# A change to a kernel

A Trainium2 kernel in Tile. Each change is traced through the code before it is run; then its result is given, and at the end why.

## The inputs

From the reference program:

~~~python
D_MODEL = 1024
BATCH = 1
SEQ = 256
DEPTH = 1
HEAD_DIM = 64
GRID_W = 64
NA_HEADS = 8
NA_WIN_ROWS = 8
NA_WIN_COLS = 16
NA_QCOL_BLOCK = 16
NA_KCOL_BLOCK = NA_QCOL_BLOCK + NA_WIN_COLS
DIL_CONFIGS = ((128, 1), (512, 4), (2048, 16))
DIL_HEADS_PER_GROUP = 4
DIL_N_GROUPS = len(DIL_CONFIGS)
DIL_QBLOCK = 64
ROT_DIM = HEAD_DIM // 4
ROPE_THETA = 500000.0
NA_WIDTH = NA_HEADS * HEAD_DIM
DIL_WIDTH = DIL_N_GROUPS * DIL_HEADS_PER_GROUP * HEAD_DIM
DIL_OUT_WIDTH = DIL_HEADS_PER_GROUP * HEAD_DIM
IN_WIDTH = 3 * NA_WIDTH + 3 * DIL_WIDTH + 2 * D_MODEL
PEER_HEADS = 8
PEER_NKEYS = 128
PEER_NEXPERTS = PEER_NKEYS * PEER_NKEYS
PEER_QDIM = 256
PEER_TOPK = 16
PEER_CHUNK = 256
PLE_DIM = 256
RMS_EPS = 1e-6
CHUNK = 64
Q_BLOCK = 128
MIX_WIDTH = D_MODEL
POOL_WIDTH = MIX_WIDTH // 2
POOL_WINDOWS = (2, 4, 8, 16)
POOL_GROUPS = len(POOL_WINDOWS)
POOL_GROUP_DIM = POOL_WIDTH // POOL_GROUPS
ATTN_WIDTH = MIX_WIDTH - POOL_WIDTH
DIFF_HEAD_DIM = 64
D_FF = 2816
EPS = 1e-6
def setup_inputs(seed=0):
    out = dict(first_inputs(seed))
    for name, value in second_inputs(seed + 1).items():
        if name != "x":
            out[name + "_2"] = value
    return out
def setup_inputs(seed=0):
    import zlib
    import numpy as np
    out = dict(_drawn_inputs(seed))
    spreads = {}
    factors = {'qk_norm_na': 3.072,
     'qk_norm_dil': 3.832,
     'norm_ple': 5.058,
     'lambda_q1_2': 2.919,
     'conv_b_2': 5.147,
     'pool_scale_2': 2.752,
     'attn_norm_g_2': 3.005,
     'norm_ffn_g_2': 3.534}
    for name, (base, spread) in spreads.items():
        noise = np.random.default_rng([zlib.crc32(name.encode()), seed]).standard_normal(out[name].shape)
        drawn = base * np.exp(spread * noise) if base else spread * noise
        out[name] = jnp.asarray(drawn.astype(out[name].dtype))
    for name, factor in factors.items():
        out[name] = (out[name] * factor).astype(out[name].dtype)
    return out
~~~

## The kernel

This version passes the check below. Parts that the changes do not touch are left out, as marked.

~~~python
from contextlib import ExitStack, contextmanager, nullcontext
import numpy as np
import concourse.bass as bass
import concourse.tile as tile
from concourse import mybir
from concourse._compat import with_exitstack
F32 = mybir.dt.float32
F32R = mybir.dt.float32r
F16 = mybir.dt.float16
BF = mybir.dt.bfloat16
I32 = mybir.dt.int32
U32 = mybir.dt.uint32
AF = mybir.ActivationFunctionType
OP = mybir.AluOpType
AX = mybir.AxisListType
PSUM = bass.MemoryType.PSUM
P = 128
S = 256
D = 1024
KD = D // P
EPS = 1e-6
NEG = -1.0e30
NKEY = 128
TOPK = 16
NROUTE = 48
NFIRST = 112
TAIL = 2
GGATE = 0
QSTEP = 2
USTEP = 1
STEPS = (2, 2, 2)
WIDTH = (2, 3)
MIX_ORDER = (4, 5, 6, 0, 1, 2, 3, 7)
GSCALE = 16384.0
NPAIR = 22
G_MIX, G_FFN, G_PLE, G_MIX2, G_FFN2 = 0, 8, 16, 24, 32
QK_NA, QK_DIL, P_SCALE, A_GAIN, CONV_W, CONV_B = 40, 42, 44, 48, 52, 184
N_SMALL = 228
C_ID, C_BONE, C_INVF = 0, 128, 256
N_CONST = 257
ROW = [TOPK // (r + 1) for r in range(TOPK)]
OFF = [sum(ROW[:r]) for r in range(TOPK)]
NCAND = sum(ROW)
class HL:
    def __init__(self, hi, lo):
        self.hi, self.lo = hi, lo
    def __getitem__(self, i):
        return HL(self.hi[i], self.lo[i])
class Stream:
    def __init__(self, ctx, tc, nc, units, raw_bufs=4, part_bufs=3):
        self.tc, self.nc, self.units = tc, nc, units
        self.raw_bufs, self.ahead = raw_bufs, part_bufs - 1
        self.raw_pool = ctx.enter_context(tc.tile_pool(name="wraw", bufs=raw_bufs))
        self.part_pool = ctx.enter_context(tc.tile_pool(name="wpart", bufs=part_bufs))
        self.raw, self.part = {}, {}
        self.loaded = self.split_to = self.used = 0
    def load(self, n):
        while self.loaded < min(n, len(self.units)):
            src = self.units[self.loaded]
            w = src.shape[1]
            r = self.raw_pool.tile([P, 1024], F32, name="wr", tag="wr")
            self.nc.sync.dma_start(r[:, :w], src)
            self.raw[self.loaded] = (r, w)
            self.loaded += 1
    def split(self, n):
        while self.split_to < min(n, len(self.units)):
            i = self.split_to
            self.load(i + 1)
            r, w = self.raw.pop(i)
            hi = self.part_pool.tile([P, 1024], F32R, name="wh", tag="wh")
            lo = self.part_pool.tile([P, 1024], F32R, name="wl", tag="wl")
            self.last = [self.nc.scalar.activation(hi[:, :w], r[:, :w], AF.Copy).ins,
                         self.nc.vector.tensor_tensor(lo[:, :w], r[:, :w], hi[:, :w].bitcast(F32), op=OP.subtract).ins]
            self.part[i] = HL(hi, lo)
            self.split_to += 1
            self.load(self.split_to + self.raw_bufs)
    @contextmanager
    def first(self):
        with self.tc.issue_after(self.last[0]), self.tc.issue_after(self.last[1]):
            yield
    def get(self, ahead=None):
        i = self.used
        self.split(i + 1 + (self.ahead if ahead is None else ahead))
        self.used += 1
        return self.part.pop(i)
class Background:
    def __init__(self, stream):
        self.stream = stream
        self.jobs = []
        self.width = 1
    def add(self, gen):
        self.jobs.append(gen)
    def step(self, n=1):
        for _ in range(n):
            done = []
            for job in self.jobs[:self.width]:
                try:
                    with self.stream.first():
                        next(job)
                except StopIteration:
                    done.append(job)
            self.jobs = [j for j in self.jobs if j not in done]
    def drain(self):
        while self.jobs:
            self.step()
def run(gen):
    for _ in gen:
        pass
@with_exitstack
def block_kernel(ctx, tc, nc, a, out, dbg=None):
    TT, TS, STT, ACT = nc.vector.tensor_tensor, nc.vector.tensor_scalar, nc.vector.scalar_tensor_tensor, nc.scalar.activation
    MM = nc.tensor.matmul
    def debug(name, ap):
        if dbg is not None and name in dbg:
            nc.sync.dma_start(dbg[name], ap)
    cst = ctx.enter_context(tc.tile_pool(name="cst", bufs=1))
    keep = ctx.enter_context(tc.tile_pool(name="keep", bufs=1))
    pmm = ctx.enter_context(tc.tile_pool(name="pmm", bufs=2, space=PSUM))
    ptr = ctx.enter_context(tc.tile_pool(name="ptr", bufs=2, space=PSUM))
    nc.scalar.preload_act_table_set("natural_log_exp_and_others")
    x = keep.tile([P, 2, D], F32, name="x")
    ident = cst.tile([P, P], F32, name="ident")
    nc.scalar.dma_start(ident, a["con"][:, :P])
    for n in range(2):
        for t in range(2):
            c = slice(n * 512, (n + 1) * 512)
            nc.sync.dma_start(x[:, t, c], a["x"][t][:, c])
    small = cst.tile([P, N_SMALL], F32, name="small")
    nc.scalar.dma_start(small, a["small"])
    eps = cst.tile([P, 1], F32, name="eps")
    nc.vector.memset(eps, EPS)
    ones = cst.tile([P, P], F32, name="ones")
    nc.vector.memset(ones, 1.0)
    mhalf = cst.tile([P, 2], F32, name="mhalf")
    nc.vector.memset(mhalf, -0.5)
    identb = cst.tile([P, P], BF, name="identb")
    nc.vector.tensor_copy(identb, ident)
    order = []
    order += [a["w_v"][i] for i in range(10)]
    order += [a["w_q"][i] for i in range(20)]
    order += [a["w_g"][i] for i in range(16)]
    order += [a["w_br"][0]]
    for i in range(KD):
        if i + 1 < KD:
            order.append(a["w_br"][i + 1])
        if i < KD - TAIL:
            order.append(a["w_out"][i])
    order += [a["w_out"][i] for i in range(KD - TAIL, KD)]
    order += [a["w_query"][i] for i in range(16)]
    order += [a["u"][i] for i in range(NKEY)]
    order += [a["v"][i] for i in range(NKEY)]
    order += [a["w_ple"][i] for i in range(2)]
    order += [a["w_ple_gate"][i] for i in range(KD)]
    order += [a["w2_vp"][i] for i in range(4)]
    order += [a["w2_qk"][i] for i in range(8)]
    order += [a["w2_vp"][4 + i] for i in range(4)]
    order += [a["w_o"][k] for k in MIX_ORDER]
    for g in range(NPAIR):
        order += [a["w_up"][g], a["w_up"][NPAIR + g]]
        if 0 < g < NPAIR - TAIL + 1:
            order.append(a["w_down"][g - 1])
    order += [a["w_down"][g] for g in range(NPAIR - TAIL, NPAIR)]
    st = Stream(ctx, tc, nc, order, raw_bufs=4, part_bufs=3)
    st.load(4)
    bg = Background(st)
    hT = HL(keep.tile([P, KD, S], F32R, name="h_hi"), keep.tile([P, KD, S], F32R, name="h_lo"))
    def mm3(o, l, r, start, stop):
        MM(o, lhsT=l.hi, rhs=r.hi, start=start, stop=False)
        MM(o, lhsT=l.hi, rhs=r.lo, start=False, stop=False)
        MM(o, lhsT=l.lo, rhs=r.hi, start=False, stop=stop)
    def split(dst, src):
        ins = ACT(dst.hi, src, AF.Copy)
        TT(dst.lo, src, dst.hi.bitcast(F32), op=OP.subtract)
        return ins
    def even_odd(ap):
        return ap.rearrange("p (t n) -> p n t", t=2)
    def in_order(ap):
        return ap.rearrange("p (n t) -> p n t", t=2)
    def rms_rstd(pool):
        ss = pool.tile([P, 2, 2], F32, name="ss")
        rstd = pool.tile([P, 2], F32, name="rstd")
        junk = pool.tile([P, 512], F32, name="junk", bufs=1)
        for n in range(2):
            for t in range(2):
                ACT(junk, x[:, t, n * 512:(n + 1) * 512], AF.Square, scale=1.0 / 32, accum_out=ss[:, n, t:t + 1])
        STT(ss[:, 0, :], ss[:, 0, :], EPS, ss[:, 1, :], op0=OP.add, op1=OP.add)
        nc.gpsimd.tensor_tensor(rstd, ss[:, 0, :], mhalf, op=OP.pow)
        return rstd
    class Norm:
        def __init__(self, g0, ordered=False):
            self.g0, self.ordered, self.tiles = g0, ordered, {}
        def transposes(self, t, n):
            for k2 in (2 * n, 2 * n + 1):
                if k2 not in self.tiles:
                    self.tiles[k2] = ptr.tile([P, 2, S], F32, name="tr", tag="mm")
                for j in range(2):
                    k = 2 * k2 + j
                    nc.tensor.transpose(self.tiles[k2][:, j, t * P:(t + 1) * P], x[:, t, k * P:(k + 1) * P], ident)
        def evacuate(self, n):
            for k in range(4 * n, 4 * n + 4):
                g = small[:, self.g0 + k:self.g0 + k + 1]
                src, dst = self.tiles[k // 2][:, k % 2, :], hT[:, k, :]
                if self.ordered:
                    src, dst = even_odd(src), HL(in_order(dst.hi), in_order(dst.lo))
                ACT(dst.hi, src, AF.Identity, scale=g)
                STT(dst.lo, src, g, dst.hi.bitcast(F32), op0=OP.mult, op1=OP.subtract)
        def rest(self):
            self.transposes(1, 1)
            self.evacuate(1)
    def token_row(pool, rstd, ordered=False):
        dg = pool.tile([P, 2, P], F32, name="dg", bufs=1)
        for t in range(2):
            TS(dg[:, t, :], ident, rstd[:, t:t + 1], None, op0=OP.mult)
        p = ptr.tile([P, S], F32, name="row", tag="mm")
        MM(p, lhsT=ones, rhs=dg, start=True, stop=True)
        row = pool.tile([P, S], F32, name="row", bufs=1)
        if ordered:
            ACT(in_order(row), even_odd(p), AF.Copy)
        else:
            ACT(row, p, AF.Copy)
        return row
    def rescale(pool, row, dst, bufs=2):
        for k in range(0, KD, 2):
            r = pool.tile([P, 2, S], F32, name="rsc", bufs=bufs)
            TT(r, hT.hi[:, k:k + 2, :].bitcast(F32), hT.lo[:, k:k + 2, :].bitcast(F32), op=OP.add)
            TT(r, r, row[:, None, :].to_broadcast([P, 2, S]), op=OP.mult)
            split(dst[:, k:k + 2, :], r)
    def feature_unit(o, w, rhs, half=None):
        for k in range(KD):
            if k == KD // 2 and half is not None:
                half()
            mm3(o, w[:, k * P:(k + 1) * P], rhs[:, k, :], k == 0, k == KD - 1)
    def new_acc():
        return [pacc.tile([P, 512], F32, name=f"acc{i}") for i in range(4)]
    def token_unit(acc, w, lhs, k, first, last):
        for t in range(2):
            for n in range(2):
                mm3(acc[2 * t + n], lhs[:, k, t * P:(t + 1) * P], w[:, n * 512:(n + 1) * 512], first, last)
    def finish(acc, lhs_k, add, norm=None):
        ws = [st.get(2 - i) for i in range(len(lhs_k))]
        quarters = [(t, n) for n in range(2) for t in range(2)]
        for b, (t, n) in enumerate(quarters):
            for i, w in enumerate(ws):
                l, k = lhs_k[i]
                mm3(acc[2 * t + n], l[:, k, t * P:(t + 1) * P], w[:, n * 512:(n + 1) * 512], False, i == len(ws) - 1)
            add(t, n)
            if norm is not None and b:
                norm.transposes(*quarters[b - 1])
                if b == 2:
                    norm.evacuate(0)
    def token_stage(acc, lhs, ks, add, norm, first=None):
        for i, k in enumerate(ks[:-TAIL]):
            token_unit(acc, st.get(0 if first and not i else None), lhs, k, i == 0, False)
            if first and not i:
                first()
        finish(acc, [(lhs, k) for k in ks[-TAIL:]], add, norm)
    def add_to_x(acc):
        def add(t, n):
            c = slice(n * 512, (n + 1) * 512)
            TT(x[:, t, c], x[:, t, c], acc[2 * t + n], op=OP.add)
        return add
    with ExitStack() as ph:
        big = ph.enter_context(tc.tile_pool(name="b1", bufs=1))
# ... lines 264 to 270 left out
        bones = big.tile([P, P], F32, name="bones")
        nc.sync.dma_start(bones, a["con"][:, C_BONE:C_BONE + P])
        rot = big.tile([P, 2, S], F32, name="rot")
        nc.sync.dma_start(rot, a["rot"])
        mask = big.tile([P, 2, 512], BF, name="mask")
        with tc.tile_pool(name="mraw", bufs=1) as nr:
            mraw = nr.tile([P, 1024], F32, name="mraw")
            nc.sync.dma_start(mraw, a["dil_mask"])
            nc.vector.tensor_copy(mask.rearrange("p a b -> p (a b)"), mraw)
        wk = ph.enter_context(tc.tile_pool(name="w1", bufs=2))
        qkd = big.tile([P, 2, 6, S], F32, name="qkd")
        qka = big.tile([P, 2, 4, S], F32, name="qka")
        vv = big.tile([P, 2, 1280], F32, name="vv")
        gates = big.tile([P, 16, S], F32, name="gates")
        o_na = HL(big.tile([P, 4, S], F32R, name="ona_h"), big.tile([P, 4, S], F32R, name="ona_l"))
        o_dil = HL(big.tile([P, 2, S], F32R, name="odil_h"), big.tile([P, 2, S], F32R, name="odil_l"))
        banks = ExitStack()
        psc = banks.enter_context(tc.tile_pool(name="psc", bufs=2, space=PSUM))
        def head_norm(raw, sq, dst, g0, rope):
            ss = ptr.tile([P, 2, S], F32, name="tr", tag="mm")
            MM(ss, lhsT=bones, rhs=sq, start=True, stop=True)
            yield
            rs = wk.tile([P, 2, S], F32, name="rs")
            ACT(rs, ss, AF.Ln, scale=1.0 / 64, bias=eps)
            ACT(rs, rs, AF.Exp, scale=-0.5)
            qn = wk.tile([P, 2, S], F32, name="qn") if rope else dst
# ... lines 297 to 299 left out
            if rope:
                r2 = wk.tile([P, 2, S], F32, name="r2")
                nc.vector.stream_shuffle(r2, qn, [i + 8 if i < 8 else i - 8 if i < 16 else i for i in range(32)])
                TT(qn, qn, rot[:, 0:1, :].to_broadcast([P, 2, S]), op=OP.mult)
                TT(r2, r2, rot[:, 1:2, :].to_broadcast([P, 2, S]), op=OP.mult)
                TT(dst, qn, r2, op=OP.add)
        def scores():
            return psc.tile([P, 1024], F32, name="sc")
        def dilated(j):
            po, cj = 64 * (j % 2), j // 2
            row = slice(po, po + 64)
            sc = scores()
            for qt in range(2):
                q = slice(qt * P, (qt + 1) * P)
                o = sc[:, qt * 512:(qt + 1) * 512]
                MM(o, lhsT=identb, rhs=mask[:, qt, :], start=True, stop=False)
                MM(o[:, :S], lhsT=qkd[row, 0, cj, q], rhs=qkd[row, 1, cj, :], start=False, stop=False)
                for g in (1, 2):
                    MM(o[:, (g + 1) * P:(g + 2) * P], lhsT=qkd[row, 0, 2 * g + cj, q], rhs=qkd[row, 1, 2 * g + cj, q], start=False, stop=g == 2)
            yield
            mx = wk.tile([P, 8], F32, name="mx")
            nc.vector.tensor_reduce(mx[:, 0:2], sc.rearrange("p (a b) -> p a b", a=2), axis=AX.X, op=OP.max)
            TS(mx[:, 2:4], mx[:, 0:2], -0.125, None, op0=OP.mult)
            pr = wk.tile([P, 2, 512], F32, name="pr", tag="pr")
            for qt in range(2):
                ACT(pr[:, qt, :], sc[:, qt * 512:(qt + 1) * 512], AF.Exp, scale=0.125, bias=mx[:, 2 + qt:3 + qt], accum_out=mx[:, 4 + qt:5 + qt])
            nc.vector.reciprocal(mx[:, 6:8], mx[:, 4:6])
            for qt in range(2):
                TS(pr[:, qt, :], pr[:, qt, :], mx[:, 6 + qt:7 + qt], None, op0=OP.mult)
            yield
            pT = wk.tile([P, 4, S], F32, name="pT", tag="pT")
            for qt in range(2):
                p = ptr.tile([P, 4, P], F32, name="tr", tag="mm")
                for i in range(4):
                    nc.tensor.transpose(p[:, i, :], pr[:, qt, i * P:(i + 1) * P], ident)
                yield
                ACT(pT[:, :, qt * P:(qt + 1) * P], p, AF.Copy)
            pv = ptr.tile([P, S], F32, name="pv", tag="mm")
            c = 512 + j * 64
            for kt in range(2):
                MM(pv[row, :], lhsT=vv[:, kt, c:c + 64], rhs=pT[:, kt, :], start=kt == 0, stop=False)
            for g in (1, 2):
                for t in range(2):
                    q = slice(t * P, (t + 1) * P)
                    MM(pv[row, q], lhsT=vv[:, t, c + g * S:c + g * S + 64], rhs=pT[:, g + 1, q], start=False, stop=g == 2 and t == 1)
            yield
            split(HL(o_dil.hi[row, cj, :], o_dil.lo[row, cj, :]), pv[row, :])
        def neighbourhood(hp):
            bias = wk.tile([P, 4, S], F32, name="pr", tag="pr")
            nc.sync.dma_start(bias, a["na_bias"][hp])
            yield
            sc = scores()
            for i in range(4):
                hh, qt = divmod(i, 2)
                po = 64 * hh
                MM(sc[:, i * S:(i + 1) * S], lhsT=qka[po:po + 64, 0, hp, qt * P:(qt + 1) * P],
                   rhs=qka[po:po + 64, 1, hp, :], start=True, stop=True)
            yield
            pr = bias.rearrange("p a b -> p (a b)")
            STT(pr, sc, 0.125, pr, op0=OP.mult, op1=OP.add)
            mx = wk.tile([P, 12], F32, name="mxn")
            nc.vector.tensor_reduce(mx[:, 0:4], pr.rearrange("p (a b) -> p a b", a=4), axis=AX.X, op=OP.max, negate=True)
            for i in range(4):
                ACT(pr[:, i * S:(i + 1) * S], pr[:, i * S:(i + 1) * S], AF.Exp, bias=mx[:, i:i + 1], accum_out=mx[:, 4 + i:5 + i])
            nc.vector.reciprocal(mx[:, 8:12], mx[:, 4:8])
            for i in range(4):
                TS(pr[:, i * S:(i + 1) * S], pr[:, i * S:(i + 1) * S], mx[:, 8 + i:9 + i], None, op0=OP.mult)
            yield
            pT = wk.tile([P, 2, 2, S], F32, name="pTn", tag="pT")
            for hh in range(2):
                for qt in range(2):
                    p = ptr.tile([P, 2, P], F32, name="trn", tag="mm")
                    for kt in range(2):
                        c = (2 * hh + qt) * S + kt * P
                        nc.tensor.transpose(p[:, kt, :], pr[:, c:c + P], ident)
                    yield
                    ACT(pT[:, hh, :, qt * P:(qt + 1) * P], p, AF.Copy)
            pv = ptr.tile([P, S], F32, name="pvn", tag="mm")
            for hh in range(2):
# ... lines 379 to 381 left out
            yield
            neighbourhood.last = split(o_na[:, hp, :], pv)
        hP = mT = HL(big.tile([P, KD, S], F32R, name="hp_h"), big.tile([P, KD, S], F32R, name="hp_l"))
        for i in range(5):
            ps = pmm.tile([P, 2, S], F32, name="mm", tag="mm")
# ... lines 387 to 403 left out
        def heads(raw, sq, dst, g0, rope, jobs):
            yield from head_norm(raw, sq, dst, g0, rope)
            for job in jobs:
                bg.add(job)
        bg.width = WIDTH[0]
        late = ()
        for i in range(10):
            ps = pmm.tile([P, 2, S], F32, name="mm", tag="mm")
# ... lines 412 to 416 left out
            raw = wk.tile([P, 2, S], F32, name="raw", bufs=3)
            ACT(raw, ps, AF.Copy)
            sq = wk.tile([P, 2, S], F32, name="sq", bufs=3)
# ... lines 420 to 426 left out
        for i in range(8):
            ps = pmm.tile([P, 2, S], F32, name="mm", tag="mm")
# ... lines 429 to 437 left out
        pacc = banks.enter_context(tc.tile_pool(name="pacc", bufs=1, space=PSUM))
# ... lines 439 to 441 left out
        def branch(c):
            w = st.get()
            ps = pmm.tile([P, 2, S], F32, name="mm", tag="mm")
            for k in range(4):
                mm3(ps[:, 0, :], w[:, k * P:(k + 1) * P], o_na[:, k, :], k == 0, k == 3)
            for k in range(2):
                mm3(ps[:, 1, :], w[:, (4 + k) * P:(5 + k) * P], o_dil[:, k, :], k == 0, k == 1)
            m = wk.tile([P, 2, S], F32, name="mg")
            TT(m, ps, gates[:, c::8, :], op=OP.mult)
            ms = wk.tile([P, S], F32, name="ms")
            TT(ms, m[:, 0, :], m[:, 1, :], op=OP.add)
            split(mT[:, c, :], ms)
# ... lines 454 to 463 left out
    with ExitStack() as ph:
        big = ph.enter_context(tc.tile_pool(name="b2", bufs=1))
        wk = ph.enter_context(tc.tile_pool(name="w2", bufs=2))
        G = big.tile([P, NFIRST, S], F32, name="G")
        sel = big.tile([P, 4, S], F16, name="sel")
        iota4 = big.tile([P, NKEY, 4], F16, name="iota4")
# ... lines 470 to 472 left out
        def scratch(n, shape=None, dtype=F32):
            v = work[:, used[0]:used[0] + n]
            used[0] += n
            if dtype != F32:
                v = v.bitcast(dtype)
            if shape is not None:
                names = "abcd"[:len(shape)]
                v = v.rearrange(f"p ({' '.join(names)}) -> p {' '.join(names)}", **dict(zip(names, shape)))
            return v
        class Scratch:
            @staticmethod
            def tile(shape, dtype, name, bufs=1):
                return scratch(int(np.prod(shape[1:])), tuple(shape[1:]) if len(shape) > 2 else None, dtype)
# ... lines 486 to 504 left out
        sm = big.tile([P, 8], F32, name="sm")
# ... lines 506 to 509 left out
        nc.vector.tensor_copy(identh, ident)
        def top16(src, vals, idx):
            nc.vector.max(vals[:, 0:8], src)
            nc.vector.max_index(idx[:, 0:8], vals[:, 0:8], src)
            nc.vector.match_replace(src, vals[:, 0:8], src, -3.0e38)
            nc.vector.max(vals[:, 8:16], src)
            nc.vector.max_index(idx[:, 8:16], vals[:, 8:16], src)
        def lists(i):
            for t in range(2):
                for j in range(2):
                    yield
                    top16(sS[t][:, 2 * i + j, :], vs[t][:, i, j, :], ixs[t][:, i, j, :])
        def scores(i):
            p = ptr.tile([P, 2, 2, NKEY], F32, name="trs", tag="mm")
            for t in range(2):
                for j in range(2):
                    MM(p[:, t, j, :], lhsT=qT[:, 2 * i + j, t * P:(t + 1) * P], rhs=kT[:, j, :], start=True, stop=True)
            for t in range(2):
                ACT(sS[t][:, 2 * i:2 * i + 2, :], p[:, t], AF.Identity, scale=rstd[:, t:t + 1])
            bg.add(lists(i))
        normed = ExitStack()
        hp = normed.enter_context(tc.tile_pool(name="hp", bufs=1))
        hP = HL(hp.tile([P, KD, S], F32R, name="hp_h"), hp.tile([P, KD, S], F32R, name="hp_l"))
        bg.width = 1
        for i in range(8):
            ps = pmm.tile([P, 2, S], F32, name="mm", tag="mm")
            for j in range(2):
                bg.step(QSTEP)
                if i or j:
                    feature_unit(ps[:, j, :], st.get(), hT)
                else:
                    feature_unit(ps[:, j, :], st.get(0), hT, norm.rest)
                if i and not j:
                    scores(i - 1)
            if i == 0:
                rstd = rms_rstd(Scratch)
            ACT(qT[:, 2 * i:2 * i + 2, :], ps, AF.Copy)
            if i == 2:
                rescale(Scratch, token_row(Scratch, rstd), hP)
                assert used[0] <= 72 * S
        def tree(m, out):
            for n in (8, 4, 2):
                TT(m[:, :, :n], m[:, :, :n], m[:, :, n:2 * n], op=OP.add)
            TT(out, m[:, :, 0], m[:, :, 1], op=OP.add)
        def routing(t):
# ... lines 555 to 562 left out
            for h in range(8):
                top16(cand[:, h, :], sc[:, h, :], pos[:, h, :])
                yield
            TT(sc2, sc, sc[:, :, 0:1].to_broadcast([P, 8, TOPK]), op=OP.subtract)
            ACT(sc2, sc2, AF.Exp)
            nc.vector.tensor_reduce(sm, sc2, axis=AX.X, op=OP.add)
            nc.vector.reciprocal(sm, sm)
            TT(gate.rearrange("p k h -> p h k"), sc2, sm[:, :, None].to_broadcast([P, 8, TOPK]), op=OP.mult)
            fh = fx.rearrange("p a r h -> p h a r")
            nc.vector.tensor_copy(fh, ix)
            nc.vector.tensor_copy(posf.rearrange("p k h -> p h k"), pos)
            yield
            d1 = prod[:, 0, 0, :, :]
            TT(d1[:, 1:, :], fx[:, 0, 1:, :], fx[:, 0, :-1, :], op=OP.subtract)
            nc.vector.tensor_copy(fx[:, 0, 1:, :], d1[:, 1:, :])
            full = [P, TOPK, TOPK, 8]
            per_row = lambda r: r[:, :, None, :].to_broadcast(full)
# ... lines 580 to 586 left out
            tree(prod, ids)
            TT(r2, posf, ids[:, 1], op=OP.subtract)
            yield
            TT(reached, per_slot(r2), per_row(rows[:, 2]), op=OP.is_equal)
# ... lines 591 to 594 left out
            p = ptr.tile([P, 2, P], F16, name="tri", tag="mm")
            for i in range(2):
                nc.tensor.transpose(p[:, i, :], ids[:, i].rearrange("p k h -> p (k h)"), identh)
            pg = ptr.tile([P, P], F32, name="trr", tag="mm")
            nc.tensor.transpose(pg, gate.rearrange("p k h -> p (k h)"), ident)
            yield
            sl = slice(t * P, (t + 1) * P)
            ACT(sel[:, 0:2, sl], p, AF.Copy)
            ACT(sel[:, 2, sl], pg, AF.Copy, scale=GSCALE)
            STT(sel[:, 3, sl], pg, GSCALE, sel[:, 2, sl], op0=OP.mult, op1=OP.subtract)
        def gate_group(g, n):
            sl = slice(4 * g, 4 * g + 4)
            full = [P, 2, NKEY, 4]
            o = wk.tile([P, 4, NKEY, 4], F16, name="onehot", tag="act")
            TT(o[:, :2], iota4[:, None, :, :].to_broadcast(full), sel[:, 0:2, None, sl].to_broadcast(full), op=OP.is_equal)
            TT(o[:, 2:], o[:, 1:2].to_broadcast(full), sel[:, 2:4, None, sl].to_broadcast(full), op=OP.mult)
            p = ptr.tile([P, 4, NKEY], F32, name="trg", tag="mm")
# ... lines 612 to 614 left out
            gates = p.rearrange("p t e -> p e t")
            for part, lo, hi in ((G, 0, NFIRST), (G2, NFIRST, NKEY)):
                m = min(max(n, lo), hi)
                if m > lo:
                    STT(part[:, :m - lo, sl], gates[:, lo:m], 1.0 / GSCALE, part[:, :m - lo, sl], op0=OP.mult, op1=OP.mult)
                if m < hi:
                    ACT(part[:, m - lo:, sl], gates[:, m:hi], AF.Copy, scale=1.0 / GSCALE)
        def slot(i):
            return G[:, i, :] if i < NFIRST else G2[:, i - NFIRST, :]
        done = 0
        for i in range(NKEY):
            ps = pmm.tile([P, 2, S], F32, name="mm", tag="mm")
            feature_unit(ps[:, 0, :], st.get(), hP if i < 8 else hT)
            if i == 0:
                scores(7)
                for t in range(2):
                    bg.add(routing(t))
            if i == 2:
                for d, r in ((hT.hi, hP.hi), (hT.lo, hP.lo)):
                    ACT(d, r.bitcast(F32), AF.Copy)
            if i == 7:
                normed.close()
                G2 = ph.enter_context(tc.tile_pool(name="G2", bufs=1)).tile([P, NKEY - NFIRST, S], F32, name="G2")
            n = 4 * done
            if n:
                ge = wk.tile([P, S], F32, name="ge")
# ... lines 641 to 644 left out
            if i < NROUTE:
                bg.step(USTEP)
            else:
                bg.drain()
                goal = min(S // 4, (i + 1 - NROUTE) * (S // 4) // (NKEY - 3 - NROUTE))
                while done < goal:
                    with st.first() if GGATE else nullcontext():
                        gate_group(done, i + 1)
                    done += 1
        acc = new_acc()
        held = []
        for i in range(NKEY):
            if i % 2 == 0:
                av = wk.tile([P, 2, 2, S], F32R, name="av", tag="act")
                av = HL(av[:, 0], av[:, 1])
                split(av, G[:, i:i + 2, :] if i < NFIRST else G2[:, i - NFIRST:i + 2 - NFIRST, :])
            if i < NKEY - TAIL:
                token_unit(acc, st.get(), av, i % 2, i == 0, False)
            else:
                held.append((av, i % 2))
        norm = Norm(G_PLE)
        finish(acc, held, add_to_x(acc), norm)
        debug("x2", x)
    with ExitStack() as ph:
        big = ph.enter_context(tc.tile_pool(name="b3", bufs=1))
        wk = ph.enter_context(tc.tile_pool(name="w3", bufs=2))
        praw = big.tile([P, 2, S], F32, name="praw")
        nc.sync.dma_start(praw, a["p"])
        pT = HL(big.tile([P, 2, S], F32R, name="p_h"), big.tile([P, 2, S], F32R, name="p_l"))
        split(pT, praw)
        pp = big.tile([P, 4, 512], F32, name="pp")
        wp = [st.get(2), st.get(2)]
        for i in range(4):
            t, n = divmod(i, 2)
            ps = pmm.tile([P, 512], F32, name="pp", tag="mm")
            for k in range(2):
                mm3(ps, pT[:, k, t * P:(t + 1) * P], wp[k][:, n * 512:(n + 1) * 512], k == 0, k == 1)
            ACT(pp[:, i, :], ps, AF.Copy)
        acc = new_acc()
        sg = big.tile([P, 4, 512], F32, name="sg")
        rstd = None
        def begin():
            nonlocal rstd
            norm.rest()
            rstd = rms_rstd(wk)
        def add(t, n):
            i, c = 2 * t + n, slice(n * 512, (n + 1) * 512)
            ACT(sg[:, i, :], acc[i], AF.Sigmoid, scale=rstd[:, t:t + 1])
            TT(sg[:, i, :], sg[:, i, :], pp[:, i, :], op=OP.mult)
            TT(x[:, t, c], x[:, t, c], sg[:, i, :], op=OP.add)
        norm2 = Norm(G_MIX2, ordered=True)
        token_stage(acc, hT, range(KD), add, norm2, begin)
        banks.close()
        debug("x3", x)
    with ExitStack() as ph:
        big = ph.enter_context(tc.tile_pool(name="b4", bufs=1))
        wk = ph.enter_context(tc.tile_pool(name="w4", bufs=2))
        invf = big.tile([P, 1], F32, name="invf")
        nc.sync.dma_start(invf, a["con"][:, C_INVF:])
        posi = big.tile([P, S], I32, name="posi")
        nc.sync.dma_start(posi, a["positions"].partition_broadcast(P))
        ang = big.tile([P, S], F32, name="ang")
        nc.vector.tensor_copy(ang, posi)
        TS(ang, ang, invf, None, op0=OP.mult)
        rnd = big.tile([P, S], F32, name="rnd")
# ... lines 710 to 713 left out
        for bits in (3, 11, 19, None):
            c = rest if bits is None else np.floor(rest * 2.0 ** (bits + 2)) / 2.0 ** (bits + 2)
            rest -= c
            STT(ang, rnd, -float(np.float32(c)), ang, op0=OP.mult, op1=OP.add)
        trig = big.tile([P, 2, S], F32, name="trig")
        wrap = big.tile([P, S], F32, name="wrap")
# ... lines 720 to 726 left out
        lamr = big.tile([P, 4, 64], F32, name="lamr")
        nc.sync.dma_start(lamr, a["lam"].rearrange("a b -> (a b)").partition_broadcast(P))
        lam = big.tile([P, 4], F32, name="lam")
        lj = big.tile([P, 64], F32, name="lj")
# ... lines 731 to 733 left out
        lam_init = 0.8 - 0.6 * float(np.exp(-0.0))
        TT(lam[:, 2:3], lam[:, 0:1], lam[:, 1:2], op=OP.subtract)
        TS(lam[:, 3:4], lam[:, 2:3], lam_init, None, op0=OP.add)
        lamc = lam[:, 3:4]
        cm = big.tile([P, P], F32, name="cm")
        nc.sync.dma_start(cm, a["chunk_mask"])
        cmb = big.tile([P, P], BF, name="cmb")
        nc.vector.tensor_copy(cmb, cm)
        band = big.tile([P, 4, 2, S], F32, name="band")
        nc.sync.dma_start(band, a["band"])
        pw = big.tile([P, 4, P], F32, name="pw")
        nc.sync.dma_start(pw, a["pool_w"])
        qk = big.tile([P, 2, 4, S], F32, name="qk")
        vp = big.tile([P, 2, 2, 512], F32, name="vp")
        mix = HL(big.tile([P, KD, S], F32R, name="mx_h"), big.tile([P, KD, S], F32R, name="mx_l"))
        banks = ExitStack()
        psc = banks.enter_context(tc.tile_pool(name="psc", bufs=2, space=PSUM))
        def rope(raw, dst):
            r2 = wk.tile([P, 2, S], F32, name="r2")
            nc.vector.stream_shuffle(r2, raw, [i ^ 16 for i in range(32)])
            r1 = wk.tile([P, 2, S], F32, name="r1")
            TT(r1, raw, trig[:, 0:1, :].to_broadcast([P, 2, S]), op=OP.mult)
            TT(r2, r2, trig[:, 1:2, :].to_broadcast([P, 2, S]), op=OP.mult)
            TT(dst, r1, r2, op=OP.add)
        def differential(h):
            base = psc.tile([P, 2, 512], F32, name="sc")
            for qt in range(2):
                e = P * (qt + 1)
                sc = base[:, :, qt * P:qt * P + e]
                for n in range(2):
                    po = 64 * n
                    MM(sc[:, n, :], lhsT=qk[po:po + 64, 0, h, qt * P:(qt + 1) * P], rhs=qk[po:po + 64, 1, h, :e], start=True, stop=False)
                    MM(sc[:, n, e - P:], lhsT=identb, rhs=cmb, start=False, stop=True)
            yield
            attn = []
            for qt in range(2):
                e = P * (qt + 1)
                sc = base[:, :, qt * P:qt * P + e]
                mx = wk.tile([P, 8], F32, name="mxd")
                nc.vector.tensor_reduce(mx[:, 0:2], sc, axis=AX.X, op=OP.max)
                TS(mx[:, 2:4], mx[:, 0:2], -0.125, None, op0=OP.mult)
                pr = wk.tile([P, 2, e], F32, name=f"prd{qt}")
                for n in range(2):
                    ACT(pr[:, n, :], sc[:, n, :], AF.Exp, scale=0.125, bias=mx[:, 2 + n:3 + n], accum_out=mx[:, 4 + n:5 + n])
                nc.vector.reciprocal(mx[:, 6:8], mx[:, 4:6])
                TT(mx[:, 7:8], mx[:, 7:8], lamc, op=OP.mult)
                TS(pr[:, 1, :], pr[:, 1, :], mx[:, 7:8], None, op0=OP.mult)
                STT(pr[:, 0, :], pr[:, 0, :], mx[:, 6:7], pr[:, 1, :], op0=OP.mult, op1=OP.subtract)
                attn.append(pr)
            yield
            p = ptr.tile([P, 3, P], F32, name="tra", tag="mm")
            nc.tensor.transpose(p[:, 0, :], attn[0][:, 0, :], ident)
            for kt in range(2):
                nc.tensor.transpose(p[:, 1 + kt, :], attn[1][:, 0, kt * P:(kt + 1) * P], ident)
            yield
            aT = wk.tile([P, 3, P], F32, name="aT")
            ACT(aT, p, AF.Copy)
            yield
            po_ = ptr.tile([P, 2, P], F32, name="tro", tag="mm")
            hc = slice(h * P, (h + 1) * P)
            MM(po_[:, 0, :], lhsT=aT[:, 0, :], rhs=vp[:, 0, 0, hc], start=True, stop=True)
            for kt in range(2):
                MM(po_[:, 1, :], lhsT=aT[:, 1 + kt, :], rhs=vp[:, 0, kt, hc], start=kt == 0, stop=kt == 1)
            yield
            s2 = wk.tile([P, 4], F32, name="s2")
            on = wk.tile([P, 2, P], F32, name="on")
# ... lines 800 to 806 left out
            p = ptr.tile([P, S], F32, name="trx", tag="mm")
            for qt in range(2):
                nc.tensor.transpose(p[:, qt * P:(qt + 1) * P], on[:, qt, :], ident)
            yield
            of = wk.tile([P, S], F32, name="of")
            TS(even_odd(of), in_order(p), small[:, A_GAIN + h:A_GAIN + h + 1], 1.0 - lam_init, op0=OP.mult, op1=OP.mult)
            split(mix[:, 4 + h, :], of)
        def pooling(g):
            p = ptr.tile([P, S], F32, name="trp", tag="mm")
# ... lines 816 to 818 left out
            dT = wk.tile([P, S], F32, name="dT")
            ACT(dT, p, AF.Copy)
            yield
            p = ptr.tile([P, S], F32, name="trq", tag="mm")
            MM(p, lhsT=pw[:, g, :], rhs=dT, start=True, stop=True)
            yield
            of = wk.tile([P, S], F32, name="of")
            TS(of, p, small[:, P_SCALE + g:P_SCALE + g + 1], None, op0=OP.mult)
            split(mix[:, g, :], of)
        def token_block(which, c):
            nonlocal rstd
            ps = pmm.tile([P, 2, S], F32, name="mm", tag="mm")
# ... lines 831 to 844 left out
            if begins:
                row = token_row(wk, rms_rstd(wk), True)
                p = ptr.tile([P, 2, P], F32, name="trr", tag="mm")
                for t in range(2):
                    nc.tensor.transpose(p[:, t, :], row[:, t * P:(t + 1) * P], ident)
                rstd = wk.tile([P, 2], F32, name="rstdn")
# ... lines 851 to 857 left out
        for h in range(4):
            ps = pmm.tile([P, 2, S], F32, name="mm", tag="mm")
# ... lines 860 to 862 left out
            raw = wk.tile([P, 2, S], F32, name="raw", bufs=3)
# ... lines 864 to 875 left out
        pacc = banks.enter_context(tc.tile_pool(name="pacc", bufs=1, space=PSUM))
# ... lines 877 to 881 left out
    with ExitStack() as ph:
        big = ph.enter_context(tc.tile_pool(name="b5", bufs=1))
        wk = ph.enter_context(tc.tile_pool(name="w5", bufs=2))
        fg = big.tile([P, D], F32, name="fg")
# ... lines 886 to 888 left out
        held = []
        for g in range(NPAIR + 1):
            if g < NPAIR:
                ys, up = [], []
                for j in range(2):
                    ct = j * NPAIR + g
                    ps = (ptr if j else pmm).tile([P, 1, S], F32, name="up", tag="mm")
# ... lines 896 to 904 left out
                for j, (ps, taps, ct) in enumerate(up):
                    y = wk.tile([P, S], F32, name=f"y{j}")
                    u = wk.tile([P, S], F32, name=f"u{j}")
# ... lines 908 to 912 left out
                sl = wk.tile([P, S], F32, name="sl")
                ACT(sl, ys[0], AF.Silu)
                sm = wk.tile([P, S], F32, name="sm")
                TT(even_odd(sm), in_order(sl), in_order(ys[1]), op=OP.mult)
                cur = HL(wk.tile([P, 1, S], F32R, name="f_h", bufs=4), wk.tile([P, 1, S], F32R, name="f_l", bufs=4))
# ... lines 918 to 926 left out
        for t in range(2):
            y = wk.tile([P, D], F32, name="yo")
# ... lines 929 to 933 left out
EVEN_ODD = np.concatenate([np.arange(0, S, 2), np.arange(1, S, 2)])
ROPE = np.tile(np.concatenate([np.arange(16) + o for o in (0, 32, 16, 48)]), 2)
def _cols(w):
    k, n = w.shape
    return w.reshape(k // P, P, n // P, P).transpose(2, 1, 0, 3).reshape(n // P, P, k)
def _blocks(w):
    n = w.shape[1]
    return w.reshape(2, 4, P, n // S, S).transpose(3, 0, 2, 1, 4).reshape(n // S * 2, P, 4 * S)
def _per_partition(v):
    return np.asarray(v).reshape(-1, P).T
# ... lines 944 to 1002 left out
    con = np.zeros((P, N_CONST), np.float32)
# ... lines 1004 to 1014 left out
def kernel(**inputs):
    import concourse.bacc as bacc
    from concourse.bass_utils import run_bass_kernel_spmd
    arrays = _arrays(inputs)
    nc = bacc.Bacc("TRN2", target_bir_lowering=False, num_devices=1)
    a = {n: nc.dram_tensor(f"in_{n}_dram", v.shape, mybir.dt.from_np(v.dtype), kind="ExternalInput").ap() for n, v in arrays.items()}
    out = nc.dram_tensor("out_0_dram", (2, P, D), F32, kind="ExternalOutput").ap()
    with tile.TileContext(nc) as tc:
        block_kernel(tc, nc, a, out)
    r = run_bass_kernel_spmd(nc, [{f"in_{n}_dram": v for n, v in arrays.items()}], core_ids=[0])
    return r.results[0]["out_0_dram"].transpose(1, 0, 2).reshape(1, S, D)
~~~

## The check

Each version is built for the chip and then run in the instruction-level simulator with its race detector on. The run must end, and the outputs must be finite and agree with the reference within bounds. A version can fail by a data race, a semaphore race, a deadlock, NaN or inf, wrong values, a read of memory that it has not written, or a refusal by the build. The simulator fills memory that was never written with NaN and refuses most reads of bytes that still belong to an earlier tile. Tile gives a tile its slot at its first write; tiles of one tag take their slots in the order in which the code first writes them, while other ready work may be reordered; a deadlock over slots is found when the kernel is built.

## Change 1, to the kernel above

~~~diff
--- before.py
+++ after.py
@@ -25,6 +25,7 @@
 NROUTE = 48
 NFIRST = 112
 TAIL = 2
+WARM = 8
 GGATE = 0
 QSTEP = 2
 USTEP = 1
@@ -54,12 +55,15 @@
         self.part_pool = ctx.enter_context(tc.tile_pool(name="wpart", bufs=part_bufs))
         self.raw, self.part = {}, {}
         self.loaded = self.split_to = self.used = 0
+    def pieces(self, i, w):
+        return [slice(0, w)] if i else [slice(0, w // 2), slice(w // 2, w)]
     def load(self, n):
         while self.loaded < min(n, len(self.units)):
             src = self.units[self.loaded]
             w = src.shape[1]
             r = self.raw_pool.tile([P, 1024], F32, name="wr", tag="wr")
-            self.nc.sync.dma_start(r[:, :w], src)
+            for c in self.pieces(self.loaded, w):
+                self.nc.sync.dma_start(r[:, c], src[:, c])
             self.raw[self.loaded] = (r, w)
             self.loaded += 1
     def split(self, n):
@@ -69,8 +73,9 @@
             r, w = self.raw.pop(i)
             hi = self.part_pool.tile([P, 1024], F32R, name="wh", tag="wh")
             lo = self.part_pool.tile([P, 1024], F32R, name="wl", tag="wl")
-            self.last = [self.nc.scalar.activation(hi[:, :w], r[:, :w], AF.Copy).ins,
-                         self.nc.vector.tensor_tensor(lo[:, :w], r[:, :w], hi[:, :w].bitcast(F32), op=OP.subtract).ins]
+            for c in self.pieces(i, w):
+                self.last = [self.nc.scalar.activation(hi[:, c], r[:, c], AF.Copy).ins,
+                             self.nc.vector.tensor_tensor(lo[:, c], r[:, c], hi[:, c].bitcast(F32), op=OP.subtract).ins]
             self.part[i] = HL(hi, lo)
             self.split_to += 1
             self.load(self.split_to + self.raw_bufs)
@@ -103,6 +108,24 @@
     def drain(self):
         while self.jobs:
             self.step()
+class Order:
+    def __init__(self, tc, nc):
+        self.tc, self.nc, self.start = tc, nc, None
+        self.engines = [e.engine for e in (nc.tensor, nc.vector, nc.scalar)]
+    def begin(self):
+        if self.start is None:
+            self.start = len(self.nc.cur_bb.bb.instructions)
+    def end(self):
+        if self.start is None:
+            return
+        last = {}
+        for i in self.nc.cur_bb.bb.instructions[self.start:]:
+            if i.engine in self.engines:
+                if i.engine in last:
+                    info = mybir.DependencyInfo(mybir.DependencyClass.NoSync, mybir.DependencyReason.DATA)
+                    self.tc.add_manual_dep(i, last[i.engine].name, info, reason="order")
+                last[i.engine] = i
+        self.start = None
 def run(gen):
     for _ in gen:
         pass
@@ -117,52 +140,59 @@
     keep = ctx.enter_context(tc.tile_pool(name="keep", bufs=1))
     pmm = ctx.enter_context(tc.tile_pool(name="pmm", bufs=2, space=PSUM))
     ptr = ctx.enter_context(tc.tile_pool(name="ptr", bufs=2, space=PSUM))
-    nc.scalar.preload_act_table_set("natural_log_exp_and_others")
     x = keep.tile([P, 2, D], F32, name="x")
-    ident = cst.tile([P, P], F32, name="ident")
-    nc.scalar.dma_start(ident, a["con"][:, :P])
-    for n in range(2):
+    def load_x(n):
         for t in range(2):
             c = slice(n * 512, (n + 1) * 512)
             nc.sync.dma_start(x[:, t, c], a["x"][t][:, c])
+    ident = cst.tile([P, P], F32, name="ident")
+    nc.scalar.dma_start(ident, a["con"][:, :P])
+    load_x(0)
     small = cst.tile([P, N_SMALL], F32, name="small")
     nc.scalar.dma_start(small, a["small"])
+    nc.scalar.preload_act_table_set("natural_log_exp_and_others")
     eps = cst.tile([P, 1], F32, name="eps")
     nc.vector.memset(eps, EPS)
     ones = cst.tile([P, P], F32, name="ones")
     nc.vector.memset(ones, 1.0)
+    p = ptr.tile([P, P], F32, name="warm", tag="mm")
+    for i in range(WARM):
+        nc.tensor.matmul(p, lhsT=ones, rhs=ones, start=True, stop=True)
     mhalf = cst.tile([P, 2], F32, name="mhalf")
     nc.vector.memset(mhalf, -0.5)
     identb = cst.tile([P, P], BF, name="identb")
     nc.vector.tensor_copy(identb, ident)
-    order = []
-    order += [a["w_v"][i] for i in range(10)]
-    order += [a["w_q"][i] for i in range(20)]
-    order += [a["w_g"][i] for i in range(16)]
-    order += [a["w_br"][0]]
+    units = []
+    units += [a["w_v"][i] for i in range(10)]
+    units += [a["w_q"][i] for i in range(20)]
+    units += [a["w_g"][i] for i in range(16)]
+    units += [a["w_br"][0]]
     for i in range(KD):
         if i + 1 < KD:
-            order.append(a["w_br"][i + 1])
+            units.append(a["w_br"][i + 1])
         if i < KD - TAIL:
-            order.append(a["w_out"][i])
-    order += [a["w_out"][i] for i in range(KD - TAIL, KD)]
-    order += [a["w_query"][i] for i in range(16)]
-    order += [a["u"][i] for i in range(NKEY)]
-    order += [a["v"][i] for i in range(NKEY)]
-    order += [a["w_ple"][i] for i in range(2)]
-    order += [a["w_ple_gate"][i] for i in range(KD)]
-    order += [a["w2_vp"][i] for i in range(4)]
-    order += [a["w2_qk"][i] for i in range(8)]
-    order += [a["w2_vp"][4 + i] for i in range(4)]
-    order += [a["w_o"][k] for k in MIX_ORDER]
+            units.append(a["w_out"][i])
+    units += [a["w_out"][i] for i in range(KD - TAIL, KD)]
+    units += [a["w_query"][i] for i in range(16)]
+    units += [a["u"][i] for i in range(NKEY)]
+    units += [a["v"][i] for i in range(NKEY)]
+    units += [a["w_ple"][i] for i in range(2)]
+    units += [a["w_ple_gate"][i] for i in range(KD)]
+    units += [a["w2_vp"][i] for i in range(4)]
+    units += [a["w2_qk"][i] for i in range(8)]
+    units += [a["w2_vp"][4 + i] for i in range(4)]
+    units += [a["w_o"][k] for k in MIX_ORDER]
     for g in range(NPAIR):
-        order += [a["w_up"][g], a["w_up"][NPAIR + g]]
+        units += [a["w_up"][g], a["w_up"][NPAIR + g]]
         if 0 < g < NPAIR - TAIL + 1:
-            order.append(a["w_down"][g - 1])
-    order += [a["w_down"][g] for g in range(NPAIR - TAIL, NPAIR)]
-    st = Stream(ctx, tc, nc, order, raw_bufs=4, part_bufs=3)
+            units.append(a["w_down"][g - 1])
+    units += [a["w_down"][g] for g in range(NPAIR - TAIL, NPAIR)]
+    st = Stream(ctx, tc, nc, units, raw_bufs=4, part_bufs=3)
+    st.load(1)
+    load_x(1)
     st.load(4)
     bg = Background(st)
+    order = Order(tc, nc)
     hT = HL(keep.tile([P, KD, S], F32R, name="h_hi"), keep.tile([P, KD, S], F32R, name="h_lo"))
     def mm3(o, l, r, start, stop):
         MM(o, lhsT=l.hi, rhs=r.hi, start=start, stop=False)
@@ -184,6 +214,7 @@
             for t in range(2):
                 ACT(junk, x[:, t, n * 512:(n + 1) * 512], AF.Square, scale=1.0 / 32, accum_out=ss[:, n, t:t + 1])
         STT(ss[:, 0, :], ss[:, 0, :], EPS, ss[:, 1, :], op0=OP.add, op1=OP.add)
+        order.end()
         nc.gpsimd.tensor_tensor(rstd, ss[:, 0, :], mhalf, op=OP.pow)
         return rstd
     class Norm:
@@ -237,6 +268,7 @@
             for n in range(2):
                 mm3(acc[2 * t + n], lhs[:, k, t * P:(t + 1) * P], w[:, n * 512:(n + 1) * 512], first, last)
     def finish(acc, lhs_k, add, norm=None):
+        order.begin()
         ws = [st.get(2 - i) for i in range(len(lhs_k))]
         quarters = [(t, n) for n in range(2) for t in range(2)]
         for b, (t, n) in enumerate(quarters):
~~~

### Trace

1. The diff, hunk by hunk.
 - `WARM = 8`: a constant.
 - `pieces`, `load`, `split`: unit 0 is loaded and split in two column halves; every other unit is one piece. Tags "wr", "wh", "wl" keep their shapes.
 - `class Order`: between `begin()` and `end()`, each tensor, vector or scalar instruction gets a NoSync edge to its predecessor on its engine.
 - Prologue: `load_x(0)` and `load_x(1)` replace the x loops, the table preload moves down, and eight matmuls write a `ptr` tile "warm" of tag "mm". The list `order` becomes `units`, and `order` becomes the object.
 - `rms_rstd`: `order.end()` before the gpsimd pow.
 - `finish`: `order.begin()` at its head.

2. Are the halves of unit 0 complete? With w = 1024 the slices are 0:512 and 512:1024, in both DMA and split. Each ACT half reads what one DMA wrote, and each `TT` half reads `hi[:, c]`, written just before it. A width w gives w//2 to w in any case, so no column is missed. `self.last` ends as the second half's pair, and `first()` needs only one pair. Nothing is left unwritten.

3. Who writes x before its readers? `load_x(0)` covers columns 0:512 for both t, `load_x(1)` covers 512:1024, after `st.load(1)`. These writes precede every compute use of x in the code, so tracked dependencies order them. `st.load(4)` adds units 1 to 3; four raw slots hold units 0 to 3.

4. Are the warm matmuls legal? `ones` is [128,128] fp32, written by the memset above them. The output is 128 fp32 columns, 512 bytes, inside one 2 KiB bank. All have `start=True`, and nobody reads the tile, so it is released after the eighth. The Trainium skill's PSUM page says a first matmul clears the written bits of its bank, not data; the next tile's owner also begins with its own write. `ptr` keeps two slots of one bank.

5. Do the names resolve? `order` is bound before any printed call of `rms_rstd` or `finish`. The stream receives `units`, in the same sequence as before. The preload still precedes every printed ACT. The manual edge has the form of one that names the later instruction and the earlier one's name, so every edge points backwards in program order.

6. Can backward edges still block? They remove the freedom to run a ready instruction ahead of a blocked one on the same engine. A slot wait points the other way when a tile's last reader is later in the code than the next tile's first write. So the question is whether such a case lies between `begin` and `end`. The spans run from each `finish` to the next `rms_rstd`.

7. Start with the span that begins in phase 2's `finish(acc, held, add_to_x(acc), norm)`. An earlier span was closed by `rstd = rms_rstd(Scratch)`, so `self.start` is None and `begin` sets it. Call v[126] unit i. `ws = [st.get(2 - i) ...]` gives `get(2)`: split up to i+3, so units i, i+1, i+2 have parts. Then `get(1)` with used = i+1: split(i+3), nothing new. Three part slots hold v[126], v[127], w_ple[0].

8. Norm tiles in this `finish`. At b = 1, transposes(0,0) take both `ptr` slots (k2 = 0, 1). At b = 2, transposes(1,0) and `evacuate(0)` free them. At b = 3, transposes(0,1) take both again for k2 = 2, 3, held until `norm.rest`. Does phase 3 write a `ptr` tile before that? The line is `ps = pmm.tile([P, 512], F32, name="pp", tag="mm")`: another pool. This suspicion closes on that line.

9. Next, `wp = [st.get(2), st.get(2)]`. First call: used = i+2, split(i+5). Units i+3 (w_ple[1]) and i+4 (w_ple_gate[0]) go into the slots of v[126] and v[127], whose matmuls are already behind in the code. Second call: used = i+3, split(i+6). Unit i+5 (w_ple_gate[1]) needs a fourth "wh" tile. The slots hold w_ple[0], w_ple[1], gate[0]; the oldest is w_ple[0], which is `wp[0]`. Its readers are the `mm3` calls of the pp loop, the last at i = 3, k = 0. So `activation(hi[:, c], ...)` for gate[1] waits for the tensor engine's pass of pp iteration 3.

10. The pp loop by hand: iterations 0 and 1 take the two `pmm` slots. Iteration 2's first matmul needs a slot that `ACT(pp[:, 0, :], ps, AF.Copy)` frees. Iteration 3 needs `ACT(pp[:, 1, :], ...)`.

11. Is that ACT behind gate[1]'s split? Both are scalar instructions; the split is emitted in `wp = ...`, the copies after it. The span is still open: the only `end` is in `rms_rstd(wk)` inside `begin()` of `token_stage`, after `norm.rest()`, later still. So `add_manual_dep` chains the pp copy of iteration 0 transitively after gate[1]'s split. The cycle is:
 - split of gate[1] waits for release of `wp[0]`, hence matmuls of pp iteration 3;
 - these follow iteration 2, which waits for `ACT(pp[:, 0, :])` to free a `pmm` slot;
 - that ACT is ordered after the split of gate[1].
 Before the change, the ready copy could run ahead of the blocked split on ACT. The chain takes that away, whatever the timing.

12. Could a spare slot break it? `part_bufs=3`, `pmm` has `bufs=2`, and the loop has four iterations; neither number changed. The matmuls of iteration 3 cannot overtake those of iteration 2, for the tensor chain covers them too, and first writes of one tag keep code order. No spare exists.

13. Other spans, briefly. The phase 1 to phase 2 span contains `bg.step` and `st.get(0)` before `norm.rest`; `get(0)` splits no unit beyond the one about to be used, so it puts no split ahead of the readers whose slot it needs. The phase 3 to 4 span runs through `token_block`, whose lines are partly left out, so it stays undecided.

14. Weighing. Steps 2 to 5 leave no memory or legality fault. Step 11 is a closed slot cycle on every schedule, and slot deadlocks are found while the kernel is built, ahead of any value or race. The forecast is a deadlock at build, at the split of w_ple_gate[1] against the copies of `pp`.

Verdict before the run: it deadlocks (chance of passing: 8 in 100).

### Result

The version deadlocked.

~~~text
DeadlockException: Deadlock detected!
Tile wh_11331 (needed by I-11333, InstActivation from kernel.py::77) is waiting for a slot of tag 'wh' (without tag= or offset=, a tile's tag is its name) of pool 'wpart' (bufs=3); all of that tag's slots are held by wh_11245, wh_11319, wh_11325.
Tile pp_11353 (needed by I-11354, InstMatmult from kernel.py::198) is waiting for a slot of tag 'mm' of pool 'pmm' (bufs=2); all of that tag's slots are held by pp_11337, pp_11345.
Tile wr_11335 (needed by I-11336, InstDMACopy from kernel.py::66) is waiting for a slot of tag 'wr' (without tag= or offset=, a tile's tag is its name) of pool 'wraw' (bufs=4); all of that tag's slots are held by wr_11228, wr_11249, wr_11323, wr_11329.
If the tiles on a line above must be live at the same time, raise bufs= for their tag or give some of them another tag.
  line 1054, in kernel: with tile.TileContext(nc) as tc:
~~~

## Trying a fix

Step 11 found this cycle. wh_11331, needed by the ACT at line 77, is gate[1]'s part behind three held slots; pp_11353 waits behind pp_11337 and pp_11345. The second `st.get(2)` must not split a fourth part before the pp loop; `st.get(1)` keeps the chain whole.

~~~diff
--- before.py
+++ after.py
@@ -706,5 +706,5 @@
         split(pT, praw)
         pp = big.tile([P, 4, 512], F32, name="pp")
-        wp = [st.get(2), st.get(2)]
+        wp = [st.get(2), st.get(1)]
         for i in range(4):
             t, n = divmod(i, 2)
~~~

The first get leaves w_ple[0], w_ple[1] and w_ple_gate[0] in the three part slots, and the second now splits nothing. The pp copies have no blocked split ahead of them, and gate[1] is split only after `begin`, behind the readers of both w_ple units. No tile is added. The risk is a similar cycle in the span that runs into `token_block`, whose gets are left out and which this deadlock may have hidden. Chance of passing: 73 in 100.

The patched version passed the check.

The run confirms that the build completes and the check passes with `Order` whole, so the span through `token_block`, a risk inferred from left-out lines, does not deadlock; the patched version was not run on a chip. The patch cures the fault for the check. It moves the split of w_ple_gate[1] in the code from before the pp loop to after `begin`. Even without `Order`, the first write of that split had to wait for the release of one of the three part tiles, `wp[0]`, `wp[1]` or gate[0]. Neither the warm matmuls nor the halves of unit 0 were tested alone.

## Why change 1 failed

The deciding rule comes from the code: an in-order edge must not place the instruction that leads to a slot's release after the instruction that waits for that slot. Before the change the same `wp` line stood without `Order`, so a ready pp copy could pass the blocked split on the scalar engine. The waiting raw tile in the message is a consequence: an unsplit raw tile keeps its slot.

On a chip. The build stops while the instructions are being ordered, so no program exists and nothing reaches a chip.

The trace in hindsight. The forecast was right, and steps 9 to 11 decided it. Step 13 left the span through `token_block` undecided because lines are left out; the patched version keeps `Order` there and builds, which settles it. Its look at the first span omits the later `st.get()` at j = 1 before `rms_rstd(Scratch)`, but the units whose slots that call reuses have their readers already behind. The halves of unit 0, the warm matmuls and the preload move also stand in the patched version. The trace named no second fault, and none showed.

To carry over. When a change pins instructions of an engine to code order, check each prefetch inside the pinned span: count the tiles it first writes against `bufs`, and see whether the reader that frees the reused slot is, or depends on, a later instruction of the engine on which the write waits.
